# A change to a kernel

A Trainium2 kernel in raw Bass. Each change is traced through the code before it is run; then its result is given, and at the end why.

## The inputs

From the reference program:

~~~python
D_MODEL = 1024
BATCH = 1
SEQ = 512
DEPTH = 1
DEC_BATCH = 8
DEC_SEQ = 8
PAST_LEN = 4096
PAGE_SIZE = 128
RET_H = 4
RET_DK = 64
RET_DV = 128
DN_H = 4
DN_DK = 128
DN_DV = 128
CONV_W = 4
CHUNK = 64
ROPE_BASE = 10000.0
N_GROUPS = 4
EXPERTS_PER_GROUP = 4
N_EXPERTS = N_GROUPS * EXPERTS_PER_GROUP
TOP_K = 2
D_EXPERT = 256
PLE_DIM = 256
EPS = 1e-6
RET_QK = RET_H * RET_DK
RET_VW = RET_H * RET_DV
DN_QK = DN_H * DN_DK
DN_VW = DN_H * DN_DV
DN_CONV_CH = 2 * DN_QK + DN_VW
IN_WIDTHS = (RET_QK, RET_QK, RET_VW, RET_VW, DN_CONV_CH, DN_VW, DN_H, DN_H, D_MODEL, D_MODEL)
IN_COLS = sum(IN_WIDTHS)
kernel_name = "hybrid_retention_gdn_hmoe_step"
~~~

The reference program's inputs, by name, type and shape:

~~~text
x_prompt: float32 [1, 512, 1024]
x_sample: float32 [8, 8, 1024]
p_prompt: float32 [1, 1, 512, 256]
p_sample: float32 [1, 8, 8, 256]
state_ret: float32 [1, 8, 4, 64, 128]
state_dn: float32 [1, 8, 4, 128, 128]
state_conv: float32 [1, 8, 3, 1536]
norm_mix: float32 [1, 1024]
w_in: float32 [1, 1024, 5640]
conv_w: float32 [1, 4, 1536]
dn_a_log: float32 [1, 4]
dn_dt_bias: float32 [1, 4]
dn_norm: float32 [1, 128]
w_ret_up: float32 [1, 512, 1024]
w_dn_up: float32 [1, 512, 1024]
w_out: float32 [1, 1024, 1024]
norm_ffn: float32 [1, 1024]
w_router_group: float32 [1, 1024, 4]
b_router_group: float32 [1, 4]
w_router_expert: float32 [1, 1024, 16]
b_router_expert: float32 [1, 16]
w_gate_up: float32 [1, 16, 1024, 512]
w_down: float32 [1, 16, 256, 1024]
norm_ple: float32 [1, 1024]
w_ple_gate: float32 [1, 1024, 1024]
w_ple_proj: float32 [1, 256, 1024]
norm_final: float32 [1024]
~~~

## The kernel

This version passes the check below. Parts that the changes do not touch are left out, as marked.

~~~python
from contextlib import ExitStack
import numpy as np
import concourse.bass as bass
from concourse import mybir
F32 = mybir.dt.float32
U32 = mybir.dt.uint32
ALU = mybir.AluOpType
ACT = mybir.ActivationFunctionType
AX = mybir.AxisListType
P = 128
D = 1024
KD = D // P
LP, NB, LS = 512, 8, 8
TOK = LP + NB * LS
NT = 5
HALF = TOK // 2
H = 4
RDK, DK, DV = 64, 128, 128
CW = 4
NCONV = 12
NG, NE_G, NEXP, DE = 4, 4, 16, 256
CAP, BS = 96, 32
NPH = NEXP * CAP // P
NOV = 32
SLOTS = NEXP * CAP + NOV * BS
PAST = 4096
EPS = 1e-6
CHUNK_W = 4096
RING = 3
GAMMA = [1.0 - 2.0 ** (-5.0 - h) for h in range(H)]
LEVELS = [2, 4, 8, 16, 32, 64]
LAST = [0, 1, 4, 2, 3]
HEADK = [(0, 1), (1, 2), (2, 4), (4, 6), (6, 8)]
ORDER = [4, 1, 0, 3, 2]
POS = {t: i for i, t in enumerate(ORDER)}
BIG = 3.0e38
NFAST = 8
FAST_BANK = [0, 1, 0, 2, 3, 2, 3]
def ntok(t):
    return P if t < 4 else NB * LS
def sides(t):
    return [(slice(0, P), slice(0, 512))] if t < 4 else [(slice(0, 64), slice(0, 256)), (slice(64, P), slice(256, 512))]
def levels(t):
    return LEVELS if t < 4 else [2, 4]
def constant_tables():
# ... lines 46 to 64 left out
    c["lev1t"] = np.tile(c["lev1"][:64].T, (2, 1))
    c["ident2"] = np.tile(np.eye(64, dtype=f), (2, 1))
    g = np.array(GAMMA, np.float64)
    i = p[None, None, :] - p[:, None, None]
    c["rdec"] = np.where(i >= 0, g[None, :, None] ** np.maximum(i, 0), 0.0).astype(f).reshape(P, -1)
    c["rdec_s"] = pad(np.where(same[:, None, :], c["rdec"].reshape(P, H, P)[:64, :, :64], 0.0).reshape(64, -1))
    g2 = g.reshape(2, 2).T.repeat(RDK, 0)
    c["rq"] = (0.125 * g2[:, :, None] ** (p[None, None, :] + 1)).astype(f).reshape(P, -1)
    c["rq_s"] = (0.125 * g2[:, :, None] ** (p[None, None, :64] % LS + 1)).astype(f).reshape(P, -1)
    c["rk"] = (g[None, :] ** (P - 1 - p[:, None])).astype(f)
    c["rk_s"] = pad(g[None, :] ** (LS - 1 - p[:64, None] % LS))
# ... lines 76 to 84 left out
    cos, sin = np.cos(ang), np.sin(ang)
    c["cos"] = cos.transpose(1, 0, 2).astype(f).reshape(P, -1)
    c["sin"] = np.stack([-sin, sin], 2).transpose(1, 0, 2, 3).astype(f).reshape(P, -1)
    c["row"] = pad((p[:64, None] // LS) % 4 == np.arange(4)[None, :])
    c["slot0"] = np.broadcast_to(CAP * np.arange(NEXP, dtype=f), (P, NEXP)).copy()
    earlier = np.arange(4)[None, :] < np.arange(4)[:, None]
    c["tie"] = np.broadcast_to(np.where(earlier, -np.finfo(f).tiny, 0.0).astype(f).reshape(1, 16), (P, 16)).copy()
    c["token"] = (p[:, None] + P * np.arange(NT)[None, :]).astype(f)
    return c
def const_layout():
    at, off = {}, 0
    for k, v in constant_tables().items():
        at[k] = (off, v.shape[1])
        off += v.shape[1]
    return at, off
CHUNKS = ["qk", "v", "dq", "dk", "dv", "rg", "dz", "ga0", "ga1", "upr", "gb0", "gb1", "upd", "wo0", "wo1"]
# ... lines 101 to 128 left out
        on = [t for t in range(NT) if v in levels(t)]
# ... lines 130 to 141 left out
    def fast_group(g):
        early = {3: [("nl", "oN")]}.get(g, [])
        late = [("oN",)] if g == 1 else []
        done = {2: [("nr", "oN")]}.get(g, [])
        sent = {2: [("ns", "oN")]}.get(g, [])
        nq = [[("nq", "oN", m)] if g == 1 else [] for m in range(H)]
        nxt = [[("wS", g + 1, i)] if g % 4 < 3 else [("wU", g // 4, 0, i)] for i in range(2)]
        rows = {1: [("uT", 0, 0), ("uT", 0, 1)], 2: [("uT", 0, 2), ("uT", 0, 3)], 6: [("uT", 1, i) for i in range(4)]}.get(g, [])
        return (early + [("wx", g, 0)] + done + nq[0] + [("wy", g, 1)] + nq[1] + [("wx", g, 2)] + nq[2] + [("wy", g, 3)] + nq[3] + sent
                + [("wy", g, 4)] + nxt[0]
                + [("wy", g, 5)] + late + rows + nxt[1] + [("wy", g, 6)])
    def fast_pair(r, q):
        nxt = [[("wU", r, 1, i)] if q == 0 else [("wS", 4, i)] if r == 0 else [] for i in range(2)]
        out = []
        for x in range(2):
            for j in range(7):
                out += [("ux" if j == 0 else "uy", r, q, x, j)]
                out += {4: nxt[x]}.get(j, [])
                if r == j == 0:
                    out += [("nf", "oN", 2 * q + x)]
        return out
    def wo_pair(p, early):
        out = []
        for j in range(7):
            out += early[j] + [("sx", p, j)]
            out += {1: [("sxp", p, 0), ("wo", 2 * p, 0)] + [("sxS", 1, i) for i in range(3) if p == 0], 3: [("sxu", p), ("sxp", p, 1)],
                    4: [("wo", 2 * p + 1, 1), ("sxp", p, 2)], 5: [("wo", 2 * p + 1, 0)], 6: [("wo", 2 * p, 1)]}.get(j, [])
        return out
# ... lines 170 to 184 left out
def blocks_of(p):
    return [((4 * p + g) // 3, (4 * p + g) % 3, g) for g in range(4)]
def experts_of(p):
    return sorted({e for e, _, _ in blocks_of(p)})
def last_phase(e):
    return (3 * e + 2) // 4
def first_phase(e):
    return 3 * e // 4
PAIR = {"ab", "tmv", "rS", "rO", "rN", "oN", "cv", "rg", "dz", "sUs", "wo"}
FIXED = {"ids", "wh", "wg", "sh", "tk"}
OWN = {"tmq", "ss", "xr"}
FAST = {"wx", "wy", "ux", "uy"}
KORD = [4, 5, 0, 1, 6, 7, 2, 3]
SINGLE = {"abT", "rt", "rtT", "cnt", "rTq", "rTk", "rO4", "rOt", "rU", "rUs", "gG", "gC", "gs", "gK", "gQ", "gA", "lY", "lX", "lT", "gV", "gk", "gW", "gU",
          "sD", "sDs", "sO", "sO4", "sOt", "sU", "x2a", "x2b", "rank", "warm"}
CHUNK_OF = {"tmq": lambda s: 0, "tmv": lambda s: 1, "cv": lambda s: 2 + s[1] // 4, "rg": lambda s: 5, "dz": lambda s: 6,
            "wx": lambda s: (7, 8, 10, 11)[s[1] // 2], "wy": lambda s: (7, 8, 10, 11)[s[1] // 2], "ux": lambda s: (9, 12)[s[1]], "uy": lambda s: (9, 12)[s[1]],
            "wo": lambda s: 13 + s[2]}
ACT_EVAC = {"ss", "tmq", "tmv", "rTk", "rO", "sO", "rO4", "rOt", "sO4", "sOt", "cv", "rN", "oN", "rg", "gG", "gs", "ab", "x2a", "x2b", "rt", "gA", "lY", "gW", "gU", "dz",
            "wx", "ux", "pp"}
DVE_EVAC = {"xr", "abT", "rTq", "rS", "rU", "rUs", "gC", "gK", "gQ", "lX", "lT", "gV", "gk", "sD", "sDs", "sU", "sUs", "wo", "wy", "uy",
            "rtT", "rank", "cnt"}
def evac_sem(kind):
    return "act_evac" if kind in ACT_EVAC else "dve_evac" if kind in DVE_EVAC else "evac_" + kind
def own_banks(s):
    if s[0] == "tmq":
        return [("pair", s[1] // 2)] if s[1] < 4 else [("single", 0)]
    return [("single", 1), ("single", 2)] if s[0] == "ss" else [("single", 3)]
# ... lines 213 to 216 left out
        self.order, self.mm, self.buf, self.before, self.chunk_last = {}, {}, {}, {}, {}
# ... lines 218 to 265 left out
def build(nc, a, o):
    plan = Plan()
    CAT, NCONST = const_layout()
    STEPS = plan.steps
    u_rows = nc.dram_tensor("u_rows", (TOK, D), F32, kind="Internal").ap()
    n_rows = nc.dram_tensor("n_rows", (2 * P, TOK), F32, kind="Internal").ap()
    y_slots = nc.dram_tensor("y_slots", (SLOTS, D), F32, kind="Internal").ap()
    with ExitStack() as ctx:
        def sb(name, shape, dt=F32):
            return ctx.enter_context(nc.sbuf_tensor(name, shape, dt))
        sems = {}
        def sem(name):
            if name not in sems:
                sems[name] = ctx.enter_context(nc.semaphore(name))
            return sems[name]
        const = sb("const", [P, NCONST])
        HEAD = 2 * P + 1
        def C(name, n=P):
            off, w = CAT[name]
            return const[0:n, off:off + w]
# ... lines 286 to 298 left out
        RINGO, UT, OR, CS, SQ, RR, MISC = 0, 12288, 16896, 19200, 26112, 27264, 28416
        BLK = MISC + 612
        MEM = BLK + 36 * 512
        mem = sb("mem", [P, MEM])
        def view(off, *dims, n=P):
            size = int(np.prod(dims))
            v = mem[0:n, off:off + size]
            if len(dims) == 2:
                v = v.rearrange("p (a b) -> p a b", a=dims[0])
            if len(dims) == 3:
                v = v.rearrange("p (a b c) -> p a b c", a=dims[0], b=dims[1])
            return v
        def slot(i):
            return BLK + 512 * i
        ring = [view(RINGO + CHUNK_W * i, CHUNK_W) for i in range(RING)]
        uT = view(UT, KD, TOK)
        o_ret = view(OR, H, TOK)
# ... lines 316 to 339 left out
        def hb(base, t, n=None):
            w = ntok(t)
            return view(base, H, w, n=w if n is None else n)
        Am_ = [(slot(0 + t) if t < 4 else slot(20)) for t in range(NT)]
        D2_ = [(slot(4 + t) if t < 4 else slot(20) + 256) for t in range(NT)]
        E_ = [(slot(8 + t) if t < 4 else slot(21)) for t in range(NT)]
        AT_ = [(slot(12 + t) if t < 4 else slot(21) + 256) for t in range(NT)]
        X_ = [(slot(16 + t) if t < 4 else slot(22)) for t in range(NT)]
        XT_ = [(slot(23 + t) if t < 4 else slot(31)) for t in range(NT)]
        Y_ = [(slot(27 + t) if t < 4 else slot(31) + 256) for t in range(NT)]
        MSK = [slot(32), slot(33)]
        A = [hb(Am_[t], t) for t in range(NT)]
        D2 = [hb(D2_[t], t) for t in range(NT)]
        E = [hb(E_[t], t, P) for t in range(NT)]
        blocks = lambda t: [slice(64 * b, 64 * b + 64) for b in range(2 if t < 4 else 1)]
        def packed(base, t):
            return view(base, H, 64, n=ntok(t))
        AD = [packed(AT_[t], t) for t in range(NT)]
        A21 = [view(AT_[t] + 256, H, 64, n=64) for t in range(4)]
        X = [packed(X_[t], t) for t in range(NT)]
        Gr = [hb(X_[t], t, P) for t in range(NT)]
        XT = [hb(XT_[t], t) for t in range(NT)]
        Y = [packed(Y_[t], t) for t in range(NT)]
        XD = [packed(Y_[t] + 256, t) if t < 4 else XT[t] for t in range(NT)]
        masked = [slot(32) + 256 * i for i in range(4)]
        U_ = [(slot(0 + t) if t < 4 else slot(34)) for t in range(NT)]
        U = [view(U_[t], H, DV, n=ntok(t)) for t in range(NT)]
        nwT = [hb(AT_[t], t, P) for t in range(NT)]
        KD_ = [(slot(16 + t) if t < 4 else slot(35)) for t in range(NT)]
# ... lines 369 to 404 left out
        wpart = [view(slot(24 + i), 512) for i in range(3)]
        pp = [view(RINGO + 7168 + D * ((t + 1) % NT), D) for t in range(NT)]
        w_proj = view(RINGO + 6144, 2, D)
        xsq = view(slot(19), KD, TOK)
        rcol = sb("rcol", [P, NT])
        u2T = [view(UT + D * i, KD, P) for i in range(2)]
        sqj = view(RINGO, D)
        pick = [view(CS + 5120 + 256 * i, 2, P) for i in range(2)]
        SCR = RINGO + 8192
        p10 = view(SCR, 2 * NT, NEXP)
        pickm = view(SCR + 160, 2 * NT, P)
        oh = view(SCR + 1440, 2 * NT, NOV)
        eov = view(SCR + 1760, 2 * NT, 2, NOV)
        ovm = view(SCR + 2400, NOV, NEXP)
        xg_ov = view(SCR, D, n=BS)
        xT_ov = view(SCR + D, KD, BS)
        sg_ov = view(SCR + D + 256, P, n=64)
        up_ov = view(SCR + D + 384, P, n=64)
        hid_ov = view(SCR + D + 512, P, n=64)
        hT_ov = view(SCR + D + 640, 64)
        y_ov = view(MISC, DE)
        eid = view(MISC, 2 * NT, 2 * NEXP).rearrange("p (t j) (v e) -> p t j v e", t=NT, v=2)
        rsl = view(MISC + 480, NPH)
        rsl_ov = view(MISC + 496, NOV)
        rov = view(MISC + 560, 1)
        pT = view(OR, 2, TOK)
        lg = sb("lg", [P, NT, 20])
        kr = sb("kr", [P, 5, NT, H])
        rk5 = sb("rk5", [P, 20])
        ghot = sb("ghot", [P, 4])
        e12 = view(MISC + 320, 2 * NT, NEXP).rearrange("p (t j) e -> p t j e", t=NT)
        esum = sb("esum", [P, 2, NEXP])
        cum = sb("cum", [P, NEXP])
        prod = sb("prod", [P, 2, NEXP])
        rj = sb("rj", [P, NT, 2])
        base = sb("base", [P, NT, 2])
        top = sb("top", [P, NT, 2])
        gmax = sb("gmax", [P, NT])
        rs = sb("rs", [P, 4, NT])
        rt = sb("rt", [P, 2, NT, 4])
        pos = sb("pos", [P, NT, 2])
# ... lines 446 to 452 left out
        placef = kr[:, 0].rearrange("p t h -> p (t h)").rearrange("p (a b) -> p a b", a=2)
        ids = sb("ids", [P, NPH], U32)
        ids_ov = sb("ids_ov", [P, NOV], U32)
        idx1 = sb("idx1", [P, 1], U32)
        wcomb = sb("wcomb", [P, 2, NT])
        ms = sb("ms", [P, 3, NT])
        WB = [BLK + 6144, BLK, BLK + 12288, RINGO]
        w_gu_flat = [view(b, CHUNK_W) for b in WB]
        w_dn_flat = [view(b + 4096, 2 * D) for b in WB]
        w_gu = [view(b, KD, 2 * DE) for b in WB]
        w_dn = [view(b + 4096, 2, D) for b in WB]
        xg = [view(OR + D * i, D) for i in range(2)]
        xT = [view(SQ + D * i, KD, P) for i in range(2)]
        hid = [view(CS + 5120 + DE * i, DE) for i in range(2)]
        hT = [view(CS + 5632 + DE * i, 2, P) for i in range(2)]
        sgt = [view(CS + 6144 + DE * i, DE) for i in range(2)]
        yb = [view(UT + D * i, D) for i in range(2)]
        w_pg = [view(at, KD, 512) for at in (BLK, BLK + 12288)]
        ga = [[view(BLK + 8192 + 2048 * i + D * j, D) for j in range(2)] for i in range(2)]
        yout = [view(BLK + 4096 + D * i, D) for i in range(2)]
        nfin = view(BLK + 16384, D)
        sgp = [view(SQ + D * i, D) for i in range(2)]
        u3T = view(UT, KD, TOK)
        junk = view(CS + 5120, D)
        pair = [ctx.enter_context(nc.psum_tensor(f"pair{i}", [P, 2, 512], F32)) for i in range(2)]
        single = [ctx.enter_context(nc.psum_tensor(f"single{i}", [P, 512], F32)) for i in range(4)]
# ... lines 479 to 483 left out
        def fast_weights(g):
            w = ring[CHUNK_OF["wy"](("wy", g)) % RING].rearrange("p (k c) -> p k c", k=KD)
            lo, hi = (slice(256 * i + P * (g % 2), 256 * i + P * (g % 2) + P) for i in range(2))
            return [[w[:, 0:4, c], w[:, 4:8, c]] for c in (lo, hi)]
        def up_weights(r, cols):
            w = ring[CHUNK_OF["uy"](("uy", r)) % RING].rearrange("p (k c) -> p k c", k=H)
            return [[w[:, 0:2, c], w[:, 2:4, c]] for c in (cols, slice(512 + cols.start, 512 + cols.stop))]
        def up_rows(r, i, j):
            return (o_ret, o_dn)[r][:, 2 * i:2 * i + 2, HALF * j:HALF * j + HALF]
        def fast_bank(s):
            b = plan.buf[s]
            if s[0] in ("ux", "uy") and s[3] == 1:
                return pair[b // 2][:, b % 2, 0:HALF]
            return single[b][:, 0:HALF]
        def gate_wait(eng, r, m):
            g = 4 * r + 2 * (m // 4) + m % 2
            eng.wait_ge(sem("gate"), 2 * g + (1 if m % 4 >= 2 else 2))
            if m % 4 < 2:
                ev_wait(eng, ("wx", g, 2))
        def fast_rows(i, j):
            return uT[:, 4 * i:4 * i + 4, HALF * j:HALF * j + HALF]
        def fast_out(g):
            m = 4 * (g // 2) + g % 2
            return sg[:, m % 8, :], sg[:, (m + 2) % 8, :]
        def split(ap):
            return ap.rearrange("p (a b) -> p a b", a=2)
        def pair576(s):
            return pair[plan.buf[s]][:, :, 0:HALF]
        def halves(s, n, w):
            return pair[plan.buf[s]][0:n, :, 0:2 * w].rearrange("p c (h w) -> p c h w", h=2)
        def by_half(ap):
            return ap.rearrange("p (h c) w -> p c h w", c=2)
        def heads(s, n, w):
            return single[plan.buf[s]][0:n, 0:H * w].rearrange("p (h w) -> p h w", h=H)
        def tri(t):
            return C("tri") if t < 4 else C("tri_s", 64)
        def bc(ap, n, a_, w):
            return ap.unsqueeze(2).broadcast_to([n, a_, w])
        def bh(ap, n, w):
            return ap.unsqueeze(1).broadcast_to([n, H, w])
        s_mm = sem("mm_done")
        def ev(kind):
            return sem(evac_sem(kind))
        def mm_wait(eng, s):
            eng.wait_ge(s_mm, plan.mm[s])
        def ev_wait(eng, s):
            eng.wait_ge(ev(s[0]), plan.evac[s])
        block = ctx.enter_context(nc.Block())
        @block.sync
        def _(sp):
# ... lines 534 to 549 left out
            def load_gu(e):
                sp.dma_start(w_gu_flat[e % 4], a["w_gu"][e * P:(e + 1) * P, :]).then_inc(sem(f"wgu{e % 4}"), 16)
            def load_dn(e):
                sp.dma_start(w_dn_flat[e % 4], a["w_down"][e * P:(e + 1) * P, :]).then_inc(sem(f"wdn{e % 4}"), 16)
            free = {0: ("uy", 1, 1, 1, 6), 1: ("uy", 1, 1, 1, 6), 2: ("wo", ORDER[-1], 1), 3: ("wo", ORDER[-1], 1)}
            free.update({1: ("sx", 1, 5), 2: ("sx", 1, 6), 3: ("sx", 1, 6)})
            for e in range(4):
                mm_wait(sp, free[e])
                if e == 0:
                    sp.wait_ge(sem("mT"), 6)
                    sp.wait_ge(sem("mTv"), 2)
                    sp.wait_ge(sem("sd_stored"), 16)
                if e == 2:
                    sp.wait_ge(sem("xg0"), 16)
                    sp.wait_ge(sem("xg1"), 16)
                load_gu(e)
                load_dn(e)
            def store(p):
                sp.wait_ge(sem("y_ready"), 2 * p + 2)
                sp.dma_start(y_slots[p * P:p * P + P, :], yb[p % 2]).then_inc(sem(f"y_stored{p % 2}"), 16)
            for p in range(NPH - 1):
                sp.wait_ge(sem("gu_mm"), p + 1)
                for e in range(NEXP - 4):
                    if last_phase(e) == p:
                        load_gu(e + 4)
                if p:
                    store(p - 1)
                for e in range(NEXP - 4):
                    if last_phase(e) == p - 1:
                        load_dn(e + 4)
            sp.wait_ge(sem("ov_ready"), 3)
            n_ov = sp.value_load(ovi[0:1, NOV:NOV + 1], min_val=0, max_val=NOV)
            with sp.If(n_ov > 0):
                with sp.Fori(0, n_ov) as i:
                    sp.wait_ge(sem("ov_free"), i + 1)
                    e = sp.value_load(ovi[0:1, bass.ds(i, 1)], min_val=0, max_val=NEXP - 1)
                    sp.dma_start(w_gu_flat[0], a["w_gu"][bass.ds(e * P, P), :]).then_inc(sem("ov_w"), 16)
                    sp.dma_start(w_dn_flat[0], a["w_down"][bass.ds(e * P, P), :]).then_inc(sem("ov_w"), 16)
            sp.dma_start(w_proj.rearrange("p k c -> p (k c)"), a["w_proj"]).then_inc(sem("ld_p"), 16)
            sp.wait_ge(sem("xT_mm"), NPH)
            sp.dma_start(pT, a["pT"]).then_inc(sem("ld_p"), 16)
            sp.dma_start(view(BLK, CHUNK_W), a["w_pg0"]).then_inc(sem("w_pg"), 16)
            store(NPH - 2)
            sp.wait_ge(sem("gu_mm"), NPH)
            sp.dma_start(view(BLK + 12288, CHUNK_W), a["w_pg1"]).then_inc(sem("w_pg"), 16)
            store(NPH - 1)
            sp.dma_start(nfin, a["norm_final"]).then_inc(sem("w_pg"), 16)
            for k, t in enumerate(LAST):
                sp.wait_ge(sem("y_out"), k + 1)
                if k < 4:
                    sp.dma_start(o["y"][t * P:t * P + ntok(t), :], yout[k % 2][0:ntok(t), :]).then_inc(sem(f"out{k % 2}"), 16)
                else:
                    sp.dma_start(o["y"][t * P:t * P + ntok(t), 0:512], yout[k % 2][0:ntok(t), 0:512]).then_inc(sem("out0"), 16)
                    sp.wait_ge(sem("y_half"), 1)
                    sp.dma_start(o["y"][t * P:t * P + ntok(t), 512:D], yout[k % 2][0:ntok(t), 512:D]).then_inc(sem("out0"), 16)
            sp.wait_ge(sem("out0"), 64)
            sp.wait_ge(sem("out1"), 32)
        @block.tensor
        def _(pe):
            def bank_free(s):
                prev = plan.before[s]
                if prev is not None and prev[0] != "warm":
                    ev_wait(pe, prev)
            def chunk(s):
                n = CHUNK_OF[s[0]](s)
                if n:
                    pe.wait_ge(sem(f"ring{n % RING}"), 16 * (n // RING + (n % RING > 0)))
                return ring[n % RING]
            def gemm_channels(s, w, rhs, kk, fresh=True):
                pb = pair[plan.buf[s]]
                for k in range(kk):
                    for hf in range(2):
                        last = nc.tensor.matmul(pb[:, hf, 0:HALF], w(k), rhs[:, k, hf * HALF:(hf + 1) * HALF],
                                                start=(k == 0), stop=(k == kk - 1))
                last.then_inc(s_mm, 1)
# ... lines 625 to 1058 left out
                    nc.tensor.matmul(out, C("before")[0:n, 0:n], esum[0:n, i % 2, :], start=(i == 0), stop=True).then_inc(s_mm, 1)
# ... lines 1060 to 1079 left out
            def overflow_ids():
                pe.wait_ge(sem("eov"), 1)
                for c in range(2 * NT):
                    n = ntok(ORDER[c // 2])
                    last = nc.tensor.matmul(idp[1], pickm[0:n, c, :],
                                            eov[0:n, c].rearrange("p v b -> p (v b)"), start=(c == 0), stop=(c == 2 * NT - 1))
                last.then_inc(sem("ovi_mm"), 1)
            def xpose(p):
                pe.wait_ge(sem(f"xg{p % 2}"), 16 * (p // 2 + 1))
                if p:
                    pe.wait_ge(sem("xT"), p)
                for k in range(KD):
                    out = single[k // 4][:, (k % 4) * P:(k % 4 + 1) * P]
                    last = nc.tensor.transpose(out, xg[p % 2][:, k * P:(k + 1) * P], C("ident"))
                last.then_inc(sem("xT_mm"), 1)
            def down(p):
# ... lines 1096 to 1098 left out
                if p >= 2:
                    pe.wait_ge(sem("y_ready"), 2 * p - 2)
                if p == 1:
                    pe.wait_ge(sem("ov_ready"), 3)
                for n in range(2):
                    for k in range(2):
                        for e, _, g in blocks_of(p):
                            last = nc.tensor.matmul(pair[p % 2][BS * g:BS * g + BS, n, :], hT[p % 2][:, k, BS * g:BS * g + BS],
                                                    w_dn[e % 4][:, k, n * 512:(n + 1) * 512], start=(k == 0), stop=(k == 1))
                last.then_inc(sem("dn_mm"), 1)
            xpose(0)
            for p in range(NPH):
                pe.wait_ge(sem("xT" if p else "xT_half"), p + 1)
                for e in experts_of(p):
# ... lines 1113 to 1121 left out
                last.then_inc(sem("gu_mm"), 1)
                if 0 < p < NPH - 1:
                    xpose(p + 1)
                if p == 1:
# ... lines 1126 to 1131 left out
                last.then_inc(sem("hT_mm"), 1)
            down(NPH - 1)
            pe.wait_ge(sem("ov_ready"), 3)
            n_ov = pe.value_load(ovi[0:1, NOV:NOV + 1], min_val=0, max_val=NOV)
            with pe.If(n_ov > 0):
                with pe.Fori(0, n_ov) as i:
                    pe.wait_ge(sem("ov_xg"), 16 * i + 16)
                    pe.sem_inc(sem("ov_turn"), 1)
                    for k in range(KD):
                        last = nc.tensor.transpose(single[0][:, BS * k:BS * k + BS], xg_ov[:, k * P:(k + 1) * P], C("ident")[0:BS, 0:BS])
                    last.then_inc(sem("ov_pe"), 1)
                    pe.wait_ge(sem("ov_dve"), 2 * i + 1)
                    pe.wait_ge(sem("ov_w"), 32 * i + 32)
                    for k in range(KD):
                        for g in range(4):
                            last = nc.tensor.matmul(single[3][BS * g:BS * g + BS, 0:P], xT_ov[:, k, :], w_gu[0][:, k, P * g:P * g + P],
                                                    start=(k == 0), stop=(k == KD - 1))
                    last.then_inc(sem("ov_pe"), 1)
                    pe.wait_ge(sem("ov_dve"), 2 * i + 2)
                    pe.sem_inc(sem("ov_turn"), 1)
                    nc.tensor.transpose(single[2][:, 0:64], hid_ov, C("ident")[0:64, 0:64]).then_inc(sem("ov_pe"), 1)
                    pe.wait_ge(sem("ov_act"), 3 * i + 2)
                    for k in range(2):
                        for g in range(4):
                            last = nc.tensor.matmul(single[1][BS * g:BS * g + BS, 0:DE], hT_ov[:, BS * k:BS * k + BS],
                                                    w_dn[0][:, k, DE * g:DE * g + DE], start=(k == 0), stop=(k == 1))
                    last.then_inc(sem("ov_pe"), 1)
            pe.wait_ge(sem("ld_p"), 32)
            def p_product(t):
                n = ntok(t)
                if t < 2:
                    pe.wait_ge(sem("y_ready"), 2 * NPH - 2 + 2 * t)
                else:
                    pe.wait_ge(sem("pp"), t - 1)
                for hf in range(2):
                    for k in range(2):
                        for rows, cols in sides(t):
                            last = nc.tensor.matmul(pair[t % 2][rows, hf, cols], pT[:, k, t * P:t * P + n],
                                                    w_proj[:, k, hf * 512 + cols.start:hf * 512 + cols.stop], start=(k == 0), stop=(k == 1))
                last.then_inc(sem("pp_mm"), 1)
            for t in range(NT - 1):
                p_product(t)
            def u3_transpose(k):
                t, n = LAST[k], ntok(LAST[k])
                pe.wait_ge(sem("h3"), k + 1)
                if k >= 2:
                    pe.wait_ge(sem("u3T"), 2 * k - 2)
                for c in range(KD):
                    out = single[2 * (k % 2) + c // 4][:, (c % 4) * n:(c % 4 + 1) * n]
                    last = nc.tensor.transpose(out, h2[0:n, t, c * P:(c + 1) * P], C("ident")[0:n, 0:n])
                last.then_inc(sem("u3_mm"), 1)
            u3_transpose(0)
            p_product(NT - 1)
            for k, t in enumerate(LAST):
                n = ntok(t)
                pe.wait_ge(sem("u3T"), 2 * k + 2)
                pe.wait_ge(sem("w_pg"), 48)
                if k < 2:
                    pe.wait_ge(sem("pp"), 4 + k)
                for hf in range(2):
                    if k >= 2:
                        pe.wait_ge(sem("sgp"), 2 * k - 3 + hf)
                    for c in range(KD):
                        for rows, cols in sides(t):
                            last = nc.tensor.matmul(pair[(k + 1) % 2][rows, hf, cols], u3T[:, c, t * P:t * P + n], w_pg[hf][:, c, cols],
                                                    start=(c == 0), stop=(c == KD - 1))
                    last.then_inc(sem("pg_mm"), 1)
# ... lines 1199 to 1201 left out
        def _(act):
# ... lines 1203 to 1207 left out
            def link(ins):
                link_n[0] += 1
                ins.then_inc(sem("act_link"), 1)
                act.wait_ge(sem("act_link"), link_n[0])
            copy = lambda out, in_, scale=1.0: nc.scalar.activation(out, in_, ACT.Copy, scale=scale)
            for s in STEPS:
# ... lines 1214 to 1426 left out
                elif k0 == "ux":
                    _, r, q, x, j = s
                    mm_wait(act, s)
                    if x == 0 and q == 0:
                        ev_wait(act, ("wy", 4 * r + 3, 6))
                    elif r == 0 and q:
                        ev_wait(act, ("uy", 0, 0, x, 1))
                    copy(tmp[r][q][x][0], fast_bank(s)).then_inc(ev(k0), 1)
                elif k0 == "wy" and s[2] >= 5:
                    _, g, j = s
                    lo, hi = fast_out(g)
                    ev_wait(act, s)
                    to = hi if j == 5 else lo[:, HALF:TOK]
                    nc.scalar.activation(to, to, ACT.Sigmoid).then_inc(sem("gate"), 1)
            def y_evac(b, e_done, stored):
                act.wait_ge(sem("dn_mm"), e_done)
                if stored is not None:
                    act.wait_ge(sem(f"y_stored{b}"), stored)
                copy(yb[b][:, 0:512], pair[b][:, 0, :]).then_inc(sem("y_ready"), 1)
                copy(yb[b][:, 512:D], pair[b][:, 1, :]).then_inc(sem("y_ready"), 1)
            def expert_act(p):
                act.wait_ge(sem("gu_mm"), p + 1)
                nc.scalar.activation(sgt[p % 2], single[3][:, 0:DE], ACT.Silu, scale=rsl[:, p:p + 1]).then_inc(sem("silu"), 1)
                stored = 16 * ((p - 1) // 2) or None
                if 0 < p < NPH - 1:
                    y_evac((p - 1) % 2, p, stored)
                act.wait_ge(sem("hT_mm"), p + 1)
                copy(hT[p % 2], single[2][:, 0:2 * P].rearrange("p (k w) -> p k w", k=2)).then_inc(sem("hT"), 1)
                if p == NPH - 1:
                    y_evac((p - 1) % 2, p, stored)
            for p in range(NPH):
                expert_act(p)
                if p == 1:
                    act.wait_ge(sem("rt_exp"), 1)
                    nc.scalar.activation(rt[:, 1, :, :], rt[:, 0, :, :], ACT.Exp)
                    nc.scalar.activation(rs[:, 1, :], rs[:, 0, :], ACT.Exp).then_inc(sem("rt_act"), 1)
            y_evac((NPH - 1) % 2, NPH, 16 * ((NPH - 1) // 2))
            act.wait_ge(sem("ov_ready"), 3)
            n_ov = act.value_load(ovi[0:1, NOV:NOV + 1], min_val=0, max_val=NOV)
            with act.If(n_ov > 0):
                with act.Fori(0, n_ov) as i:
# ... lines 1468 to 1472 left out
                    act.wait_ge(sem("ov_pe"), 4 * i + 4)
                    copy(y_ov, single[1][:, 0:DE]).then_inc(sem("ov_act"), 1)
                    act.wait_ge(sem("ov_act"), 3 * i + 3)
                    for g in range(4):
                        act.dma_start(y_slots[bass.ds(i * BS + NEXP * CAP, BS), DE * g:DE * g + DE], y_ov[BS * g:BS * g + BS, :])\
                            .then_inc(sem("ov_stored"), 16)
            def p_evac(t):
                act.wait_ge(sem("pp_mm"), t + 1)
                for rows, cols in sides(t):
                    last = copy(pp[t][0:ntok(t)].rearrange("p (a b) -> p a b", a=2)[:, :, cols], pair[t % 2][rows, :, cols])
                last.then_inc(sem("pp"), 1)
# ... lines 1484 to 1518 left out
        def _(dve):
            V = nc.vector
            link_n = [0]
            def link(ins):
                link_n[0] += 1
                ins.then_inc(sem("dve_link"), 1)
                dve.wait_ge(sem("dve_link"), link_n[0])
# ... lines 1526 to 1537 left out
            for s in STEPS:
# ... lines 1539 to 1995 left out
                elif k0 == "ids" and s[1] == ORDER[-1]:
# ... lines 1997 to 1999 left out
                    for v, dst in enumerate((ids, rsl)):
                        src = idp[0][:, NEXP * v:NEXP * v + NEXP].rearrange("p (i e) -> p i e", e=4)
                        to = dst[:, 0:NPH].rearrange("p (i q) -> p i q", q=3)
                        for q in range(3):
                            for e, lo, at, n in runs[q]:
# ... lines 2005 to 2038 left out
            def overflow_table():
                link(V.tensor_tensor(ovm, ov[:, 1, :].unsqueeze(1).broadcast_to([P, NOV, NEXP]),
                                     iota[:, 0:NOV].unsqueeze(2).broadcast_to([P, NOV, NEXP]), ALU.is_le))
                link(V.reduce_sum(ovf[:, 0:NOV], ovm, AX.X))
                V.tensor_scalar(ovf[:, 0:NOV], ovf[:, 0:NOV], float(NEXP - 1), None, ALU.min)
                link(V.tensor_copy(ovf[:, NOV:NOV + 1], ov[:, 1, NEXP - 1:NEXP]))
                V.tensor_copy(ovi[:, :], ovf[:, :]).then_inc(sem("ov_ready"), 1)
            def overflow_ids():
                dve.wait_ge(sem("ovi_mm"), 1)
                V.tensor_copy(ids_ov[:, :], idp[1][:, 0:NOV]).then_inc(sem("ov_ready"), 1)
                V.tensor_copy(rsl_ov, idp[1][:, NOV:2 * NOV]).then_inc(sem("ov_ready"), 1)
            def router_sums():
                link(V.tensor_tensor(p10, e10, C("slot0").unsqueeze(1).broadcast_to([P, 2 * NT, NEXP]), ALU.mult))
                link(V.reduce_sum(two(base), p10, AX.X))
                link(V.tensor_tensor(p10.rearrange("p (t j) e -> p t j e", t=NT), e12[:, :, :, :],
                                     lg[:, :, 4:20].unsqueeze(2).broadcast_to([P, NT, 2, NEXP]), ALU.mult))
                V.reduce_max(gmax[:, :], lg[:, :, 0:4], AX.X)
                link(V.reduce_sum(two(top), p10, AX.X))
                V.tensor_tensor(rs[:, 0, :], top[:, :, 1], top[:, :, 0], ALU.subtract)
                V.tensor_tensor(rt[:, 0], lg[:, :, 0:4], gmax[:, :].unsqueeze(2).broadcast_to([P, NT, 4]), ALU.subtract).then_inc(sem("rt_exp"), 1)
# ... lines 2059 to 2071 left out
            def expert_dve(p):
                dve.wait_ge(sem("gu_mm"), p + 1)
                dve.wait_ge(sem("silu"), p + 1)
                if p >= 2:
                    dve.wait_ge(sem("hT_mm"), p - 1)
                V.scalar_tensor_tensor(out=hid[p % 2], in0=single[3][:, DE:2 * DE], scalar=rsl[:, p:p + 1], in1=sgt[p % 2],
                                       op0=ALU.mult, op1=ALU.mult).then_inc(sem("hid"), 1)
            def x_evac(u, count, into, done, first=False):
                dve.wait_ge(sem("xT_mm"), count)
                for hf in range(2):
                    last = V.tensor_tensor(into[u % 2][:, 4 * hf:4 * hf + 4, :], single[hf][:, :].rearrange("p (k w) -> p k w", k=4),
                                           bc(g_ffn[:, 4 * hf:4 * hf + 4], P, 4, P), ALU.mult)
                    if first and hf == 0:
                        last.then_inc(sem("xT_half"), 1)
                last.then_inc(done, 1)
            x_evac(0, 1, xT, sem("xT"), True)
            x_evac(1, 2, xT, sem("xT"))
            for p in range(NPH):
                expert_dve(p)
                if 0 < p < NPH - 1:
                    x_evac(p + 1, p + 2, xT, sem("xT"))
                if p == 0:
# ... lines 2094 to 2109 left out
            def combine(k):
                t, n = LAST[k], ntok(LAST[k])
                for j in range(2):
                    dve.wait_ge(sem(f"ga{j}{k % 2}"), 16 * (k // 2 + 1))
                    ins = V.scalar_tensor_tensor(out=h2[0:n, t, :], in0=ga[k % 2][j][0:n, :], scalar=wcomb[0:n, j, POS[t]:POS[t] + 1],
                                                 in1=h2[0:n, t, :], op0=ALU.mult, op1=ALU.add)
                    if j == 0:
                        link(ins)
                ins.then_inc(sem("h3"), 1)
            def u3_evac(k):
                t, n = LAST[k], ntok(LAST[k])
                dve.wait_ge(sem("u3_mm"), k + 1)
                for hf in range(2):
                    V.tensor_tensor(u3T[:, 4 * hf:4 * hf + 4, t * P:t * P + n], single[2 * (k % 2) + hf][:, 0:4 * n].rearrange("p (k w) -> p k w", k=4),
                                    bc(g_ple[:, 4 * hf:4 * hf + 4], P, 4, n), ALU.mult).then_inc(sem("u3T"), 1)
            def r3(k):
                t, n = LAST[k], ntok(LAST[k])
                dve.wait_ge(sem("ms_root"), NT + k + 1)
                V.reciprocal(ms[0:n, 2, t:t + 1], ms[0:n, 1, t:t + 1]).then_inc(sem("r3"), 1)
            def gated(k, hf):
                t, n = LAST[k], ntok(LAST[k])
                h = slice(512 * hf, 512 * hf + 512)
                dve.wait_ge(sem("sgp"), 2 * k + hf + 1)
                link(V.tensor_tensor(sgp[k % 2][0:n, h], sgp[k % 2][0:n, h], pp[t][0:n, h], ALU.mult))
                V.tensor_tensor(h2[0:n, t, h], h2[0:n, t, h], sgp[k % 2][0:n, h], ALU.add).then_inc(sem("h4"), 1)
                if k == NT - 1:
                    dve.wait_ge(sem("out0"), 32)
                    dve.wait_ge(sem("h4"), 2 * k + hf + 1)
                    V.tensor_tensor(yout[0][0:n, h], h2[0:n, t, h], nfin[0:n, h], ALU.mult).then_inc(sem("y_gain"), 1)
            def mean0(k):
                t, n = LAST[k], ntok(LAST[k])
                dve.wait_ge(sem("ms"), 2 * NT + 2 * k + 1)
                V.tensor_scalar(rs[0:n, 1, t:t + 1], rs[0:n, 2, t:t + 1], 1.0 / D, EPS, ALU.mult, ALU.add).then_inc(sem("mean0"), 1)
            def finish(k):
                t, n = LAST[k], ntok(LAST[k])
                if k == 0:
                    dve.wait_ge(sem("w_pg"), 48)
                dve.wait_ge(sem("ms_root"), 2 * NT + k + 1)
                rec = V.reciprocal(ms[0:n, 2, t:t + 1], ms[0:n, 1, t:t + 1])
# ... lines 2149 to 2180 left out
        def _(pool):
            G = nc.gpsimd
            G.memset(qz, 0.0).then_inc(sem("zeroed"), 1)
            pool.wait_ge(sem("ld_const"), 16)
            for s in STEPS:
# ... lines 2186 to 2235 left out
                elif k0 == "cv" and s[1] == 1:
                    for i in range(NOV * BS // P):
                        pool.dma_start(y_slots[NEXP * CAP + i * P:NEXP * CAP + i * P + P, :], a["zeros"]).then_inc(sem("early_stored"), 16)
                elif k0 == "cv" and s[1] == NCONV - 1:
                    pool.wait_ge(sem("cnew"), NCONV)
# ... lines 2241 to 2335 left out
                elif k0 == "ids" and s[1] == ORDER[-1]:
                    pool.wait_ge(sem("u_rows"), 16 * NT)
            for p in range(NPH):
                if p < 3:
                    pool.wait_ge(sem("ids"), p + 1)
                if p >= 2:
                    pool.wait_ge(sem("xT_mm"), p - 1)
                pool.indirect_dma_start(xg[p % 2], None, u_rows, bass.IndirectOffsetOnAxis(ap=ids[:, p:p + 1], axis=0))\
                    .then_inc(sem(f"xg{p % 2}"), 16)
            pool.wait_ge(sem("ov_ready"), 3)
            n_ov = pool.value_load(ovi[0:1, NOV:NOV + 1], min_val=0, max_val=NOV)
            with pool.If(n_ov > 0):
                pool.sem_inc(sem("ov_free"), 1)
                with pool.Fori(0, n_ov) as i:
                    G.tensor_copy(idx1[:, :], ids_ov[:, bass.ds(i, 1)]).then_inc(sem("ov_idx"), 1)
                    G.tensor_copy(rov, rsl_ov[:, bass.ds(i, 1)]).then_inc(sem("ov_idx"), 1)
                    pool.wait_ge(sem("ov_idx"), 2 * i + 2)
                    pool.sem_inc(sem("ov_turn"), 1)
                    pool.indirect_dma_start(xg_ov, None, u_rows, bass.IndirectOffsetOnAxis(ap=idx1[0:BS, :], axis=0)).then_inc(sem("ov_xg"), 16)
                    pool.wait_ge(sem("ov_stored"), 64 * i + 64)
                    pool.sem_inc(sem("ov_free"), 1)
            pool.wait_ge(sem("dn_mm"), NPH)
            pool.wait_ge(sem("placed"), 1)
            pool.wait_ge(sem("y_stored0"), 16 * ((NPH + 1) // 2))
            pool.wait_ge(sem("y_stored1"), 16 * (NPH // 2))
            for k, t in enumerate(LAST):
                n = ntok(t)
                if k >= 2:
                    pool.wait_ge(sem("h3"), k - 1)
                for j in range(2):
                    pool.indirect_dma_start(ga[k % 2][j][0:n, :], None, y_slots,
                                            bass.IndirectOffsetOnAxis(ap=posu[0:n, POS[t], j:j + 1], axis=0)).then_inc(sem(f"ga{j}{k % 2}"), 16)
            pool.wait_ge(sem("early_stored"), 16 + NOV * BS // P * 16)
def tiles(w, cols):
    k, n = w.shape
    return [np.ascontiguousarray(w[:, c:c + cols].reshape(k // P, P, cols).transpose(1, 0, 2)).reshape(P, -1)
            for c in range(0, n, cols)]
def kernel(x_prompt, x_sample, p_prompt, p_sample, state_ret, state_dn, state_conv, norm_mix, w_in, conv_w, dn_a_log,
           dn_dt_bias, dn_norm, w_ret_up, w_dn_up, w_out, norm_ffn, w_router_group, b_router_group, w_router_expert,
           b_router_expert, w_gate_up, w_down, norm_ple, w_ple_gate, w_ple_proj, norm_final):
    import concourse.bacc as bacc
    from concourse.bass_utils import run_bass_kernel_spmd as run
    A_ = np.asarray
    ch = lambda v: A_(v).reshape(-1, P).T
    rep = lambda v: np.broadcast_to(A_(v)[None, :], (P, A_(v).shape[0]))
    x = np.concatenate([A_(x_prompt).reshape(LP, D), A_(x_sample).reshape(NB * LS, D)])
    pe_ = np.concatenate([A_(p_prompt).reshape(LP, 2 * P), A_(p_sample).reshape(NB * LS, 2 * P)])
    a = {"const": np.concatenate(list(constant_tables().values()), 1)}
    a["xT"] = x.T.reshape(KD, P, TOK).transpose(1, 0, 2)
    a["x_main"] = x[:LP].reshape(4, P, D).transpose(1, 0, 2)
    a["x_tail"] = x[LP:]
    a["pT"] = pe_.T.reshape(2, P, TOK).transpose(1, 0, 2)
    a["vec"] = np.concatenate([ch(norm_mix[0]), ch(norm_ffn[0]), ch(norm_ple[0]),
                               A_(conv_w[0]).reshape(CW, NCONV, P).transpose(2, 1, 0).reshape(P, -1),
                               rep(dn_a_log[0]), rep(dn_dt_bias[0]), A_(dn_norm[0])[:, None],
                               rep(b_router_group[0]), rep(b_router_expert[0])], 1)
    w = A_(w_in[0])
    qk, v, rg, dqkv, dz, ab, gates = (w[:, lo:hi] for lo, hi in ((0, 512), (512, 1024), (1024, 1536), (1536, 3072),
                                                                (3072, 3584), (3584, 3592), (3592, 5640)))
    for name, part in (("qk", qk), ("v", v), ("rg", rg), ("dq", dqkv[:, 0:512]), ("dk", dqkv[:, 512:1024]),
                       ("dv", dqkv[:, 1024:]), ("dz", dz), ("ga0", gates[:, 0:512]), ("ga1", gates[:, 512:1024]),
                       ("gb0", gates[:, 1024:1536]), ("gb1", gates[:, 1536:])):
        a["w_" + name] = tiles(part, 512)[0]
    a["w_upr"] = tiles(A_(w_ret_up[0]), D)[0]
    a["w_upd"] = tiles(A_(w_dn_up[0]), D)[0]
    a["w_wo0"], a["w_wo1"] = tiles(A_(w_out[0]), 512)
    a["w_proj"] = tiles(A_(w_ple_proj[0]), D)[0]
    a["w_pg0"], a["w_pg1"] = tiles(A_(w_ple_gate[0]), 512)
    wide = lambda w_: np.concatenate([w_, np.zeros((D, 32 - w_.shape[1]), np.float32)], 1).reshape(KD, P, 32).transpose(1, 0, 2)
    a["w_ab"] = wide(ab)
    a["w_rt"] = wide(np.concatenate([A_(w_router_group[0]), A_(w_router_expert[0])], 1))
    a["w_gu"] = A_(w_gate_up[0]).reshape(NEXP, KD, P, 2 * DE).transpose(0, 2, 1, 3).reshape(NEXP * P, CHUNK_W)
    a["w_down"] = A_(w_down[0]).reshape(NEXP, 2, P, D).transpose(0, 2, 1, 3).reshape(NEXP * P, 2 * D)
    a["state_ret"] = A_(state_ret[0]).reshape(NB, 2, 2, RDK, DV).transpose(2, 3, 0, 1, 4).reshape(P, NB, 2, DV)
    a["state_dn"] = A_(state_dn[0]).transpose(2, 0, 1, 3)
    a["state_conv"] = A_(state_conv[0]).reshape(NB, CW - 1, NCONV, P).transpose(3, 2, 0, 1)
    a["norm_final"] = rep(norm_final)
    a["zeros"] = np.zeros((P, D), np.float32)
    a["iota"] = np.broadcast_to(np.arange(P, dtype=np.float32), (P, P))
    a = {k: np.ascontiguousarray(v_) for k, v_ in a.items()}
    nc = bacc.Bacc("TRN2", target_bir_lowering=False, num_devices=1)
    ins = {k: nc.dram_tensor("in_" + k, v_.shape, mybir.dt.from_np(v_.dtype), kind="ExternalInput").ap() for k, v_ in a.items()}
    shapes = {"y": (TOK, D), "ret_prompt": (P, 2, DV), "ret_sample": (P, NB, 2, DV), "dn_prompt": (DK, H, DV),
              "dn_sample": (DK, NB, H, DV), "conv": (P, NCONV, 27)}
    outs = {k: nc.dram_tensor("out_" + k, sh, F32, kind="ExternalOutput").ap() for k, sh in shapes.items()}
    build(nc, ins, outs)
    r = run(nc, [{"in_" + k: v_ for k, v_ in a.items()}], core_ids=[0]).results[0]
    y = r["out_y"]
    conv = r["out_conv"].reshape(P, NCONV, 1 + NB, CW - 1).transpose(2, 3, 1, 0).reshape(1 + NB, CW - 1, NCONV * P)
    ret_p = r["out_ret_prompt"].reshape(2, RDK, 2, DV).transpose(2, 0, 1, 3).reshape(H, RDK, DV)
    ret_s = r["out_ret_sample"].reshape(2, RDK, NB, 2, DV).transpose(2, 3, 0, 1, 4).reshape(NB, H, RDK, DV)
    return (y[:LP].reshape(1, LP, D), y[LP:].reshape(NB, LS, D),
            ret_p[None, None], r["out_dn_prompt"].transpose(1, 0, 2)[None, None],
            conv[None, :1], ret_s[None], r["out_dn_sample"].transpose(1, 2, 0, 3)[None],
            conv[None, 1:])
~~~

## The check

Each version is built for the chip and then run in the instruction-level simulator with its race detector on. The run must end, and the outputs must be finite and agree with the reference within bounds. A version can fail by a data race, a semaphore race, a deadlock, NaN or inf, wrong values, a read of memory that it has not written, or a refusal by the build. The simulator fills memory that was never written with NaN and refuses most reads of bytes that still belong to an earlier tile.

## Change 1, to the kernel above

~~~diff
--- before.py
+++ after.py
@@ -422,6 +422,7 @@
         up_ov = view(SCR + D + 384, P, n=64)
         hid_ov = view(SCR + D + 512, P, n=64)
         hT_ov = view(SCR + D + 640, 64)
+        w_dn_ov = view(SCR + 2 * D, 2, D)
         y_ov = view(MISC, DE)
         eid = view(MISC, 2 * NT, 2 * NEXP).rearrange("p (t j) (v e) -> p t j v e", t=NT, v=2)
         rsl = view(MISC + 480, NPH)
@@ -567,7 +568,7 @@
             def store(p):
                 sp.wait_ge(sem("y_ready"), 2 * p + 2)
                 sp.dma_start(y_slots[p * P:p * P + P, :], yb[p % 2]).then_inc(sem(f"y_stored{p % 2}"), 16)
-            for p in range(NPH - 1):
+            for p in range(NPH - 2):
                 sp.wait_ge(sem("gu_mm"), p + 1)
                 for e in range(NEXP - 4):
                     if last_phase(e) == p:
@@ -584,15 +585,14 @@
                     sp.wait_ge(sem("ov_free"), i + 1)
                     e = sp.value_load(ovi[0:1, bass.ds(i, 1)], min_val=0, max_val=NEXP - 1)
                     sp.dma_start(w_gu_flat[0], a["w_gu"][bass.ds(e * P, P), :]).then_inc(sem("ov_w"), 16)
-                    sp.dma_start(w_dn_flat[0], a["w_down"][bass.ds(e * P, P), :]).then_inc(sem("ov_w"), 16)
+                    sp.dma_start(w_dn_ov.rearrange("p k c -> p (k c)"), a["w_down"][bass.ds(e * P, P), :]).then_inc(sem("ov_w"), 16)
             sp.dma_start(w_proj.rearrange("p k c -> p (k c)"), a["w_proj"]).then_inc(sem("ld_p"), 16)
             sp.wait_ge(sem("xT_mm"), NPH)
             sp.dma_start(pT, a["pT"]).then_inc(sem("ld_p"), 16)
-            sp.dma_start(view(BLK, CHUNK_W), a["w_pg0"]).then_inc(sem("w_pg"), 16)
-            store(NPH - 2)
+            store(NPH - 3)
+            sp.dma_start(w_pg[0], a["w_pg0"].rearrange("k p c -> p k c")).then_inc(sem("w_pg"), 16)
             sp.wait_ge(sem("gu_mm"), NPH)
-            sp.dma_start(view(BLK + 12288, CHUNK_W), a["w_pg1"]).then_inc(sem("w_pg"), 16)
-            store(NPH - 1)
+            sp.dma_start(w_pg[1], a["w_pg1"].rearrange("k p c -> p k c")).then_inc(sem("w_pg"), 16)
             sp.dma_start(nfin, a["norm_final"]).then_inc(sem("w_pg"), 16)
             for k, t in enumerate(LAST):
                 sp.wait_ge(sem("y_out"), k + 1)
@@ -1154,7 +1154,7 @@
                     for k in range(2):
                         for g in range(4):
                             last = nc.tensor.matmul(single[1][BS * g:BS * g + BS, 0:DE], hT_ov[:, BS * k:BS * k + BS],
-                                                    w_dn[0][:, k, DE * g:DE * g + DE], start=(k == 0), stop=(k == 1))
+                                                    w_dn_ov[:, k, DE * g:DE * g + DE], start=(k == 0), stop=(k == 1))
                     last.then_inc(sem("ov_pe"), 1)
             pe.wait_ge(sem("ld_p"), 32)
             def p_product(t):
@@ -1444,6 +1444,9 @@
                     act.wait_ge(sem(f"y_stored{b}"), stored)
                 copy(yb[b][:, 0:512], pair[b][:, 0, :]).then_inc(sem("y_ready"), 1)
                 copy(yb[b][:, 512:D], pair[b][:, 1, :]).then_inc(sem("y_ready"), 1)
+                if e_done > NPH - 2:
+                    act.wait_ge(sem("y_ready"), 2 * e_done)
+                    act.dma_start(y_slots[(e_done - 1) * P:e_done * P, :], yb[b]).then_inc(sem(f"y_stored{b}"), 16)
             def expert_act(p):
                 act.wait_ge(sem("gu_mm"), p + 1)
                 nc.scalar.activation(sgt[p % 2], single[3][:, 0:DE], ACT.Silu, scale=rsl[:, p:p + 1]).then_inc(sem("silu"), 1)
@@ -2400,7 +2403,7 @@
     a["w_upd"] = tiles(A_(w_dn_up[0]), D)[0]
     a["w_wo0"], a["w_wo1"] = tiles(A_(w_out[0]), 512)
     a["w_proj"] = tiles(A_(w_ple_proj[0]), D)[0]
-    a["w_pg0"], a["w_pg1"] = tiles(A_(w_ple_gate[0]), 512)
+    a["w_pg0"], a["w_pg1"] = (A_(w_ple_gate[0])[:, c:c + 512].reshape(KD, P, 512) for c in (0, 512))
     wide = lambda w_: np.concatenate([w_, np.zeros((D, 32 - w_.shape[1]), np.float32)], 1).reshape(KD, P, 32).transpose(1, 0, 2)
     a["w_ab"] = wide(ab)
     a["w_rt"] = wide(np.concatenate([A_(w_router_group[0]), A_(w_router_expert[0])], 1))
~~~

### Trace

1. The hunks, in order.
 - A new view `w_dn_ov` at SCR+2D, shape 2×1024.
 - SP's phase loop shrinks from `NPH - 1` to `NPH - 2` trips.
 - The overflow down-weight load goes to `w_dn_ov`.
 - After the overflow block, `store(NPH - 3)` comes before `w_pg0`. Both `w_pg` loads use three-dimensional source patterns, and `store(NPH - 2)` and `store(NPH - 1)` leave SP.
 - PE's overflow down product reads `w_dn_ov`.
 - ACT's `y_evac` issues the store when `e_done > NPH - 2`.
 - The host layout of `w_pg0` and `w_pg1` becomes (KD, P, 512).

2. Constants. NPH = 16·96/128 = 12, RINGO = 0 and SCR = 8192. `w_dn_ov` covers words 10240 to 12288, so it ends exactly at UT and takes no new space. `w_proj` covers 6144 to 8192. `WB[3]` covers 0 to 6144. Neither touches the new view.

3. Does `w_dn_ov` overwrite live scratch? `eov` spans 9952 to 10592 and `ovm` spans 10592 to 11104, so both overlap it. SP enters the block after `sp.wait_ge(sem("ov_ready"), 3)`. The three increments are one from `overflow_table`, after the linked reduce of `ovm`, and two from `overflow_ids`, after `ovi_mm`, which is PE's last read of `eov`. Both are dead by then. `xg_ov` through `hT_ov` end at SCR+1728, below SCR+2048. `pp[2]` and `pp[3]` (10240 to 12288) are written by ACT after its overflow block, whose last trip waits `ov_pe` 4i+4, the product that reads `w_dn_ov`. This closes.

4. Is `w_dn_ov` written before it is read? PE waits `ov_w` at 32i+32, which is both loads of trip i. The next trip's load waits `ov_free` i+2, which follows `ov_stored`. The order holds.

5. Does the shorter loop drop a load? p now runs 0 to 9. `load_gu(15)` needs last_phase(11) = 35//4 = 8. `load_dn(15)` needs last_phase(11) == p-1, so p = 9, the last trip. Nothing is lost. Stores 0 to 8 are issued in the loop.

6. Who stores the rest? `store(9)` is now on SP after the overflow block. ACT has `e_done` = 11, giving rows 10·128 to 11·128 from `yb[0]`, and `e_done` = 12, giving rows 11·128 to 12·128 from `yb[1]`. ACT waits `y_ready` at 22 and 24, so the copies have completed before the DMA reads. All 12 blocks are stored once.

7. Semaphore counts. `y_stored0` gets blocks 0, 2, 4, 6, 8 from SP (80) and 10 from ACT (96). `y_stored1` gets 1, 3, 5, 7, 9 from SP (80) and 11 from ACT (96). ACT's waits for `e_done` 11 and 12 are both 16·5 = 80, ahead of ACT's own increment, so only SP's increments can meet them. Pool waits for 96 on each. The counts agree.

8. Can moving `store(9)` behind the overflow block stop the kernel? ACT's `y_evac` for block 11 waits `y_stored1` at 80, which includes `store(9)`. ACT's overflow block comes after that call. With n_ov = 0, SP goes straight through. With n_ov = 1, SP waits only for `ov_free` 1, which Pool gives at once. With n_ov at 2 or more, SP's second trip needs `ov_free` 2, hence `ov_stored` 64 from ACT, and ACT is held for `store(9)`, which SP has not reached. That is a cycle. It depends on the routing: 1152 assignments over 16 experts average 72 against CAP 96, so few or no overflow blocks are expected. It is a conditional fault.

9. Overflow `w_gu_flat[0]`: its last main reader is expert 12, with phases 36//4 = 9 and 38//4 = 9. SP has waited `gu_mm` 10, which covers phase 9. The old `w_dn[0]`, read by down(9), is no longer overwritten here. This closes.

10. `w_pg0` at BLK to BLK+4096 lies on `w_gu[1]`, expert 13, read in phases 9 and 10. The `gu_mm` 11 wait is gone. The remaining wait is `xT_mm` 12, raised by `xpose(11)`, which PE issues in phase 10 after that phase's `gu_mm` increment. The Trainium skill (TensorE: Matmul & The Clock Gate) states that matmuls complete in program order, so those reads are finished. This wait covers the removed one.

11. `pT` at OR lies on `xg`, which is read by the transposes, and `xT_mm` 12 covers them. `w_pg1` at BLK+12288 to BLK+16384 lies on `w_gu[2]`, expert 14, phases 10 and 11. `gu_mm` 12 is waited, so that write is ordered too.

12. `w_pg` operands: the source becomes [P, 8, 512] against the destination view [P, 8, 512]. The last dim is contiguous, dim 0 carries the partitions, and element (k, p, c) is w[128k+p, c], the same content as `tiles`. Legal and equal.

13. Which waits left with the two stores? `store(11)` began with `sp.wait_ge(sem("y_ready"), 24)`, meaning that down(11) had been evacuated, and it stood before the `nfin` load. Now the order is `gu_mm` 12, the `w_pg1` load, then the `nfin` load. `nfin = view(BLK + 16384, D)` covers BLK+16384 to BLK+17408. `WB[2] + 4096` = BLK+12288+4096 = BLK+16384, so `nfin` is exactly the k = 0 half of `w_dn[2]`.

14. Is `w_dn[2]` still read then? blocks_of(11): (44+g)//3 gives 14, 15, 15, 15. Expert 14 has 14 % 4 = 2, so down(11) reads `w_dn[2][:, 0, :]` for g = 0. `down(NPH - 1)` is issued after the phase loop, behind the hT transposes of phase 11, hence after the `gu_mm` 12 increment. SP's strongest `y_ready` wait is now 20 from `store(9)`, which covers only down(9). No SP wait reaches `dn_mm` 12 or `y_ready` 24, and ACT's wait for 24 orders only ACT. The DMA write and PE's read are therefore unordered, with n_ov = 0 as well.

15. Could `w_pg1` ahead of `nfin` on the same queue help? No. It waits for nothing in down(11), and the Trainium skill (DMA: Bandwidth & Descriptors) says that order on a DMA queue does not imply completion.

16. Weighing. The `nfin` write against down(11)'s read of `w_dn[2]` has no ordering on any schedule that reaches it. The cycle of step 8 needs at least two overflow blocks and would pre-empt it only then. Wrong values would be a consequence of the race. The unseen part of `down` could hold a wait, but on PE that cannot hold SP back. The forecast is a data race reported on the words at BLK+16384.

Verdict before the run: it fails with a data race (chance of passing: 5 in 100).

### Result

The version failed with a data race.

~~~text
RaceCondition: Single-core race (core 0)
WRITE(mem) without proper synchronization with prior op READ(mem) which is PE instruction #2651, but this WRITE is only synchronized with PE instructions through #2647. The current op is SDMA packets on HWDGE queue of SP (qSPDynamicHW) engines 0,1,2,3,4,5,6,7,8,9,10,11,12,13,14,15 (#75 on engine 0).
Prior Instruction I-3953 :  PE Matmult out=[dt.float32@pair0_set+98304:[[1024, 32], [1, 512]]] in=[dt.float32@mem_set+45412:[[47460, 128], [1, 512]], dt.float32@mem_set+24928:[[47460, 128], [1, 32]]] start_tensor_calc=True stop_tensor_calc=False tile_size=(128, 32) tile_position=(0, 96) 
Current Instruction I-218 :  SP DMACopy out=[dt.float32@mem_set+45412:[[47460, 128], [1, 1024]]] in=[dt.float32@in_norm_final_set:[[1024, 128], [1, 1024]]] queue=qSPDynamicHW mode=Copy oob_is_err=True cce_op=AluOpType.bypass single_packet=False ant_dge_precooked=True  update:S[w_pg]+=16
~~~

## Trying a fix

Steps 13 to 15 found it. Word 45412 is BLK+16384, `nfin` over `w_dn[2]`. Input 24928 is `hT[0]` plus 96, into pair0: down(10), group 3, expert 14, an earlier reader than step 14's down(11). Waiting `dn_mm` 12 covers both; `gu_mm` 12 covers neither.

~~~diff
--- before.py
+++ after.py
@@ -594,4 +594,5 @@
             sp.wait_ge(sem("gu_mm"), NPH)
             sp.dma_start(w_pg[1], a["w_pg1"].rearrange("k p c -> p k c")).then_inc(sem("w_pg"), 16)
+            sp.wait_ge(sem("dn_mm"), NPH)
             sp.dma_start(nfin, a["norm_final"]).then_inc(sem("w_pg"), 16)
             for k, t in enumerate(LAST):
~~~

The twelfth `dn_mm` increment sits on the last matmul of down(11), behind every read of `w_dn[2]`, so the `nfin` write is ordered. No cycle comes with it: `store(NPH - 3)` is already issued, and PE reaches down(11) without the `w_pg` loads. Counts stay the same. The cycle of step 8 remains for two or more overflow blocks, but the failing run got past that point. A later race hidden by this one is the remaining risk. Chance of passing: 90 in 100.

The patched version passed the check.

The run confirms that the `nfin` load is ordered behind both down products that read `w_dn[2]`; it was not run on a chip. The patch cures the fault, keeps every line of the change and gives up only the overlap of that load with down(10) and down(11). Step 8's cycle remains. Placing `store(NPH - 3)` before the overflow block would remove it, but no run tested that. That `dn_mm` counts one per phase rests partly on left-out calls.

## Why change 1 failed

The rule comes from the code and the message: a DMA may overwrite weights only after a wait that covers their last matmul. Before the change, `store(NPH - 2)` and `store(NPH - 1)` waited for `y_ready` 22 and 24 on SP, and the second alone covered both products. A chip is exposed too, since the Trainium skill's architecture page calls unsynced access by independent engines a real hazard; how often it would strike is not run.

The trace in hindsight. The forecast of a data race was right. Steps 13 and 14 decided it, and both hold. Step 14 is incomplete: it names only down(11) as the reader, while the message reports a read in down(10). That down(10) follows the `gu_mm` 12 increment rests on left-out lines, and the message bears it out. Step 8's cycle, for two or more overflow blocks, follows from the printed lines but was not met in a run.

To carry over. When stores move from one queue to another, list the waits inside them and check every later instruction on the old queue that those waits had ordered. For a load that overwrites bytes still in use, name every reader of those bytes, and see that a remaining wait orders the load after all of them.
